# A change to a kernel

A Trainium2 kernel in Tile for eight cores. Each change is traced through the code before it is run; then its result is given, and at the end why.

## The inputs

From the reference program:

~~~python
D_MODEL = 2048
BATCH = 1
SEQ = 256
DEPTH = 1
GRID_W = 64
HEAD_DIM = 128
NA_HEADS = 8
NA_WIDTH = NA_HEADS * HEAD_DIM
NA_WIN_ROWS = 8
NA_WIN_COLS = 16
DIFF_HEADS = 4
DIFF_QK_DIM = HEAD_DIM
DIFF_V_DIM = 2 * HEAD_DIM
DIFF_QK_WIDTH = DIFF_HEADS * 2 * DIFF_QK_DIM
DIFF_WIDTH = DIFF_HEADS * DIFF_V_DIM
MIX_WIDTH = NA_WIDTH + DIFF_WIDTH
IN_WIDTH = 3 * NA_WIDTH + 2 * DIFF_QK_WIDTH + DIFF_WIDTH
D_FF = -(-8 * D_MODEL // (3 * 256)) * 256
REL_BUCKETS = 32
REL_MAX_DIST = 128
Q_BLOCK = 128
LN_EPS = 1e-5
DEEPNORM_ALPHA = (2.0 * DEPTH) ** 0.25
DEEPNORM_BETA = (8.0 * DEPTH) ** -0.25
kernel_name = "hybrid_natten_diffattn_deepnorm_encoder"
_drawn_inputs = setup_float32
def setup_float32(seed: int = 0) -> dict:
    key = jax.random.key(0)
    ks = jax.random.split(key, 20)
    f32 = jnp.float32
    beta = DEEPNORM_BETA
    col_scale = np.ones((IN_WIDTH,), dtype=np.float32)
    col_scale[2 * NA_WIDTH:3 * NA_WIDTH] = beta
    col_scale[IN_WIDTH - DIFF_WIDTH:] = beta
    w_in = jax.random.normal(ks[1], (DEPTH, D_MODEL, IN_WIDTH), f32) * (D_MODEL ** -0.5) * jnp.asarray(col_scale)
    return {
        'x': jax.random.normal(ks[0], (BATCH, SEQ, D_MODEL), f32),
        'ln_in_g': 1.0 + 0.02 * jax.random.normal(ks[2], (D_MODEL,), f32),
        'ln_in_b': 0.02 * jax.random.normal(ks[3], (D_MODEL,), f32),
        'w_in': w_in,
        'na_rpb': 0.1 * jax.random.normal(ks[4], (DEPTH, NA_HEADS, 2 * NA_WIN_ROWS - 1, 2 * NA_WIN_COLS - 1), f32),
        'lambda_q1': 0.1 * jax.random.normal(ks[5], (DEPTH, DIFF_QK_DIM), f32),
        'lambda_k1': 0.1 * jax.random.normal(ks[6], (DEPTH, DIFF_QK_DIM), f32),
        'lambda_q2': 0.1 * jax.random.normal(ks[7], (DEPTH, DIFF_QK_DIM), f32),
        'lambda_k2': 0.1 * jax.random.normal(ks[8], (DEPTH, DIFF_QK_DIM), f32),
        'diff_subln_g': 1.0 + 0.02 * jax.random.normal(ks[9], (DEPTH, DIFF_V_DIM), f32),
        'rel_bias_table': 0.1 * jax.random.normal(ks[10], (REL_BUCKETS, DIFF_HEADS), f32),
        'w_out': jax.random.normal(ks[11], (DEPTH, MIX_WIDTH, D_MODEL), f32) * (MIX_WIDTH ** -0.5) * beta,
        'ln1_g': 1.0 + 0.02 * jax.random.normal(ks[12], (DEPTH, D_MODEL), f32),
        'ln1_b': 0.02 * jax.random.normal(ks[13], (DEPTH, D_MODEL), f32),
        'w_gate': jax.random.normal(ks[14], (DEPTH, D_MODEL, D_FF), f32) * (D_MODEL ** -0.5) * beta,
        'w_up': jax.random.normal(ks[15], (DEPTH, D_MODEL, D_FF), f32) * (D_MODEL ** -0.5) * beta,
        'w_down': jax.random.normal(ks[16], (DEPTH, D_FF, D_MODEL), f32) * (D_FF ** -0.5) * beta,
        'ln2_g': 1.0 + 0.02 * jax.random.normal(ks[17], (DEPTH, D_MODEL), f32),
        'ln2_b': 0.02 * jax.random.normal(ks[18], (DEPTH, D_MODEL), f32),
    }
def setup_float32(seed=0):
    import zlib
    import numpy as np
    out = dict(_drawn_inputs(seed))
    spreads = {}
    factors = {'na_rpb': 32.744,
     'lambda_k2': 7.165,
     'diff_subln_g': 22.679,
     'ln1_g': 7.96,
     'ln1_b': 7.7,
     'ln2_g': 7.858,
     'ln2_b': 8.027}
    for name, (base, spread) in spreads.items():
        noise = np.random.default_rng([zlib.crc32(name.encode()), seed]).standard_normal(out[name].shape)
        drawn = base * np.exp(spread * noise) if base else spread * noise
        out[name] = __import__('jax').numpy.asarray(drawn.astype(out[name].dtype))
    for name, factor in factors.items():
        out[name] = (out[name] * factor).astype(out[name].dtype)
    return out
def setup_inputs():
    return {k: jnp.asarray(v).astype(jnp.bfloat16) for k, v in setup_float32(0).items()}
~~~

## The kernel

This version passes the check below.

~~~python
import numpy as np
import concourse.bass as bass
from concourse import mybir
BF = mybir.dt.bfloat16
F32 = mybir.dt.float32
ACTF = mybir.ActivationFunctionType
ALU = mybir.AluOpType
AX = mybir.AxisListType
SYNC = mybir.DependencyInfo(mybir.DependencyClass.Sync, mybir.DependencyReason.DATA)
ALPHA = 2.0 ** 0.25
LAM0 = 0.2
EPS = 1e-5
NEG = -1e30
GROUP = [list(range(8))]
HOLD = 25
def input_shard_spec():
    c = ("core_a", "core_b", "hbm")
    ab = ("core_a", "core_b")
    return {
        "x": (None, c, None),
        "na_rpb": (None, ab, None, None),
        "rel_bias_table": (None, ab),
        "w_out": (None, None, c),
        "w_gate": (None, None, ab),
        "w_up": (None, None, ab),
        "w_down": (None, None, c),
        "ln2_g": (None, c),
        "ln2_b": (None, c),
    }
def _bf16_consts():
    import ml_dtypes
    ident = np.eye(128, dtype=np.float32)
    c = np.arange(64)
    start = np.clip(c - 8, 0, 48)
    ok = (c[None, :] >= start[:, None]) & (c[None, :] < start[:, None] + 16)
    mask = np.tile(np.where(ok, 0.0, NEG).astype(np.float32), (2, 4))
    return np.concatenate([ident, mask], 1).astype(ml_dtypes.bfloat16)
def _onehot():
    import ml_dtypes
    delta = np.arange(512) - 255
    n = np.abs(delta)
    edges = np.array([1, 2, 3, 4, 5, 6, 7, 8, 12, 16, 23, 32, 46, 64, 91])
    b = np.searchsorted(edges, n, side="right") + 16 * (delta > 0)
    return (np.arange(32)[:, None] == b[None, :]).astype(ml_dtypes.bfloat16)
def kernel(tc, ins, outs):
    nc = tc.nc
    out = outs[0][0]
    v_, a_, t_, g_, s_ = nc.vector, nc.scalar, nc.tensor, nc.gpsimd, nc.sync
    blk_d = nc.inline_tensor(np.kron(np.eye(32), np.full((4, 4), 0.25)).astype(np.float32), name="blk_tbl")
    cst_d = nc.inline_tensor(_bf16_consts(), name="cst_tbl")
    oh_d = nc.inline_tensor(_onehot(), name="onehot_tbl")
    flag_d = nc.inline_tensor(
        np.array([[i % 2, 1 - i % 2] for i in range(8)], dtype=np.float32), name="flag_tbl"
    )
    pid = nc.sync.partition_id()
    pidv = nc.vector.partition_id()
    pidg = nc.gpsimd.partition_id()
    pidt = nc.tensor.partition_id()
    own = bass.ds((pidt % 2) * 128, 128)
    shr = bass.ds(128 - (pidt % 2) * 128, 128)
    with (
        tc.sbuf_pool(name="sb", bufs=1) as sb,
        tc.psum_pool(name="ps", bufs=8) as psp,
    ):
        def ps(dt=F32, n=512):
            return psp.tile([128, n], dt, tag="ps", name="ps")
        def tmp(shape, dt, nm, tag=None, bufs=None):
            if tag is None:
                return sb.tile(shape, dt, name=nm)
            return sb.tile(shape, dt, name=nm, tag=tag, bufs=bufs)
        hT = sb.tile([128, 4, 8, 128], BF, name="hT")
        hV = sb.tile([128, 16, 256], BF, name="hV")
        ug = sb.tile([128, 16, 258], BF, name="ug")
        wqkv = sb.tile([128, 12288], BF, name="wqkv", tag="big")
        wqk = wqkv[:, 0:8192].rearrange("p (k g c) -> p k g c", k=16, g=2)
        wv = wqkv[:, 8192:12288].rearrange("p (k c) -> p k c", k=16)
        wo = sb.tile([128, 16, 256], BF, name="wo")
        wg = sb.tile([128, 16, 512], BF, name="wg")
        wu = sb.tile([128, 16, 512], BF, name="wu")
        wgs = sb.tile([128, 16, 256], BF, name="wgs")
        wus = sb.tile([128, 16, 256], BF, name="wus")
        attall = [sb.tile([128, 8, 256], BF, name=f"attall{t}") for t in range(2)]
        stall = sb.tile([128, 8, 4], F32, name="stall")
        actall = [sb.tile([128, 8, 256], BF, name=f"actall{b}") for b in range(5)]
        actl = sb.tile([128, 8, 128], BF, name="actl")
        zall = [sb.tile([128, 8, 6], F32, name=f"zall{t}") for t in range(2)]
        fin = [sb.tile([128, 8, 256], BF, name=f"fin{t}") for t in range(2)]
        with tc.collective(
            replica_groups=GROUP,
            shared_outs=[x[:] for x in (hT, *attall, ug, stall, *actall, actl, *zall, *fin)],
            sems=26,
        ) as cc, tc.manual_schedule():
            sems = list(cc.sems)
            def gather(dst, src, pattern="R p f -> S p R f"):
                sem = sems.pop(0)
                inc = cc.remote_dma_broadcast_einops(dst, src, remote_sem=sem, repeat=pattern)
                cc.wait_inc(sem, inc, acquire=[dst])
            cst = sb.tile([128, 384], BF, name="cst")
            a_.dma_start(out=cst[:], in_=cst_d[:, :])
            ident, mask = cst[:, 0:128], cst[:, 128:384]
            xs = sb.tile([128, 512], BF, name="xs")
            s_.dma_start(out=xs[:], in_=ins["x"][0].rearrange("t (q f) -> (t q) f", q=4))
            blk = sb.tile([128, 128], F32, name="blk")
            a_.dma_start(out=blk[:], in_=blk_d[:, :])
            vrow = sb.tile([32, 128], BF, name="vrow")
            for i, nm in enumerate(("ln_in_g", "ln_in_b")):
                a_.dma_start(out=vrow[16 * i : 16 * i + 16, :], in_=ins[nm][:].rearrange("(k p) -> k p", p=128))
            ones_b = sb.tile([128, 512], BF, name="ones_b")
            v_.memset(ones_b[:], 1.0)
            basis = sb.tile([34, 512], BF, name="basis")
            v_.memset(basis[32:34, :], 0.0)
            g_.dma_start(out=basis[0:32, :], in_=oh_d[:, :])
            table = sb.tile([32, 1], BF, name="table")
            g_.dma_start(out=table[:], in_=ins["rel_bias_table"][:, :])
            g_.dma_start(
                out=basis[32:34, 48:496].rearrange("a (r c) -> a r c", c=64)[:, :, 0:31],
                in_=ins["na_rpb"][0][:, 4:11, :],
            )
            vrow2 = sb.tile([38, 128], BF, name="vrow2")
            for i, nm in enumerate(("ln1_g", "ln1_b")):
                g_.dma_start(out=vrow2[16 * i : 16 * i + 16, :], in_=ins[nm][0].rearrange("(k p) -> k p", p=128))
            lams = ("lambda_q1", "lambda_k1", "lambda_q2", "lambda_k2")
            flag = sb.tile([128, 2], F32, name="flag")
            loads = []
            def wload(o, i, depth=4):
                d = s_.dma_start(out=o, in_=i)
                if len(loads) >= depth:
                    tc.add_manual_dep(d.ins, loads[-depth].ins.name, SYNC, reason="pace")
                loads.append(d)
                return d
            foff = (pid % 2) * 896
            soff = (pid % 2) * 128 + 512
            off = (pid % 2) * 3072 + (pid // 2) * 256
            wflat = ins["w_in"][0].rearrange("(k p) c -> p k c", p=128)
            for j in range(4):
                for gi in range(2):
                    wload(wqk[:, j::4, gi, :], wflat[:, j::4, bass.ds(off + gi * 1024, 256)])
                    if (j, gi) == (0, 0):
                        s_.dma_start(out=flag[:], in_=flag_d[bass.ds(pid, 1), :].to_broadcast([128, 2]))
            for k in range(0, 16, 4):
                wload(wv[:, k : k + 4, :], wflat[:, k : k + 4, bass.ds(off + 2048, 256)])
            wof = ins["w_out"][0].rearrange("(k p) c -> p k c", p=128)
            for k in range(0, 16, 4):
                wload(wo[:, k : k + 4, :], wof[:, k : k + 4, :])
            wgf = ins["w_gate"][0].rearrange("(k p) c -> p k c", p=128)
            wuf = ins["w_up"][0].rearrange("(k p) c -> p k c", p=128)
            for k in range(0, 16, 4):
                wload(wg[:, k : k + 4, 0:256], wgf[:, k : k + 4, bass.ds(foff, 256)])
                wload(wu[:, k : k + 4, 0:256], wuf[:, k : k + 4, bass.ds(foff, 256)])
            for k in range(0, 16, 4):
                wload(wg[:, k : k + 4, 256:512], wgf[:, k : k + 4, bass.ds(foff + 256, 256)])
                wload(wu[:, k : k + 4, 256:512], wuf[:, k : k + 4, bass.ds(foff + 256, 256)])
            for k in range(0, 16, 4):
                wload(wgs[:, k : k + 4, :], wgf[:, k : k + 4, bass.ds(soff, 256)])
                wload(wus[:, k : k + 4, :], wuf[:, k : k + 4, bass.ds(soff, 256)])
            mhalf = sb.tile([128, 2], F32, name="mhalf")
            v_.memset(mhalf[:], -0.5)
            ones_f = sb.tile([128, 128], F32, name="ones_f")
            v_.memset(ones_f[:], 1.0)
            eps = sb.tile([128, 1], F32, name="eps")
            v_.memset(eps[:], EPS)
            co_a = sb.tile([128, 2, 2], F32, name="co_a")
            v_.memset(co_a[:, 0, 0:1], 1.0)
            warm = sb.tile([128, 1], F32, name="warm")
            a_.activation(warm[:], eps[:], ACTF.Sqrt)
            def heat(n, w=512):
                d = ps()
                for _ in range(n):
                    t_.matmul(d[:, 0:w], ones_b[:, 0:128], ones_b[:, 0:w], start=True, stop=True)
            heat(7)
            gbT = sb.tile([128, 32], F32, name="gbT")
            def rsqrt(out_, var, nm):
                sd = sb.tile([128, 1], F32, name="sd" + nm)
                a_.activation(sd[:], var, ACTF.Sqrt, bias=eps[:])
                return lambda: v_.reciprocal(out_, sd[:])
            lhs = sb.tile([34, 2], BF, name="lhs")
            bns = sb.tile([128, 6], F32, name="bns")
            v_.bn_stats(bns[:], xs[:])
            mq = sb.tile([128, 2], F32, name="mq")
            v_.bn_aggr(mq[:], bns[:])
            v_.scalar_tensor_tensor(mq[:, 1:2], mq[:, 0:1], mq[:, 0:1], mq[:, 1:2], ALU.mult, ALU.add)
            pm = ps()
            t_.matmul(pm[:, 0:2], blk[:], mq[:], start=True, stop=True)
            vp = ps(BF, 1024)
            t_.transpose(vp[:, 0:32], vrow[:], ident[0:32, 0:32])
            heat(2)
            mst = pm[:, 0:2]
            nv = sb.tile([128, 1], F32, name="nv")
            v_.tensor_scalar(nv[:], mst[:, 0:1], mst[:, 0:1], mst[:, 1:2], ALU.mult, ALU.subtract)
            v_.tensor_scalar(nv[:], nv[:], 0.0, None, ALU.min)
            sd0 = sb.tile([128, 1], F32, name="sd0")
            a_.activation(sd0[:], nv[:], ACTF.Sqrt, bias=eps[:], scale=-1.0)
            v_.tensor_copy(gbT[:], vp[:, 0:32])
            rs0 = sb.tile([128, 1], F32, name="rs0")
            v_.reciprocal(rs0[:], sd0[:])
            v_.tensor_scalar(xs[:], xs[:], mst[:, 0:1], rs0[:], ALU.subtract, ALU.mult)
            v_.tensor_scalar(lhs[0:32, :], table[:].to_broadcast([32, 2]), flag[0:32, 0:1], None, ALU.mult)
            v_.tensor_scalar(lhs[32:34, :], ident[32:34, 32:34], flag[32:34, 1:2], None, ALU.mult)
            trb = [ps(BF, 1024) for _ in range(4)]
            hp = [sb.tile([128, 128], BF, name=f"hp{j}") for j in range(4)]
            lastev = []
            for j in range(4):
                src = trb[j][:, 0:128]
                t_.transpose(src, xs[:, j * 128 : j * 128 + 128], ident)
            for j in (0, 1, 2, 3):
                src = trb[j][:, 0:128].rearrange("p (t q) -> p q t", q=4)
                hg0 = sb.tile([128, 4, 32], F32, name="hg0", tag="hg0", bufs=2)
                v_.tensor_tensor(hg0[:], src, gbT[:, j:16:4].unsqueeze(2).to_broadcast([128, 4, 32]), ALU.mult)
                lastev.append(v_.tensor_tensor(hp[j][:].rearrange("p (q t) -> p q t", q=4), hg0[:], gbT[:, 16 + j :: 4].unsqueeze(2).to_broadcast([128, 4, 32]), ALU.add))
                gather(hT[:, j], hp[j][:])
            for ld in loads[5:]:
                tc.add_manual_dep(ld.ins, lastev[3].ins.name, SYNC, reason="hold")
            heat(3)
            tp = ps()
            t_.matmul(tp[0:2, :], lhs[:], basis[:], start=True, stop=True)
            heat(4)
            g_.dma_start(out=vrow2[32:34, :], in_=ins["diff_subln_g"][0].rearrange("(k p) -> k p", p=128))
            for i in range(4):
                g_.dma_start(out=vrow2[34 + i : 35 + i, :], in_=ins[lams[i]][0:1, :])
            def hcol(k, t0=0, t1=8):
                return hT[:, k % 4, t0:t1, (k // 4) * 32 : (k // 4) * 32 + 32]
            qk = sb.tile([128, 4, 256], BF, name="qk")
            vT = sb.tile([128, 38], F32, name="vT")
            for j in range(4):
                v_.tensor_copy(hV[:, j::4, :].rearrange("p q (r t) -> p q r t", t=32), hT[:, j].rearrange("p r (q t) -> p q r t", t=32))
            trow = sb.tile([2, 512], BF, name="trow")
            toep = sb.tile([128, 2, 384], BF, name="toep")
            vp2 = ps(BF, 1024)
            pqk = [ps() for _ in range(4)]
            for n, k in enumerate((0, 4, 8, 12, 1, 5, 9, 13, 2, 6, 10, 14, 3, 7, 11, 15)):
                for i in range(4):
                    t_.matmul(pqk[i][:, 0:256], wqk[:, k, i // 2, (i % 2) * 128 : (i % 2) * 128 + 128], hcol(k), start=n == 0, stop=n == 15)
            t_.transpose(vp2[:, 0:38], vrow2[:], ident[0:38, 0:38])
            a_.copy(trow[:], tp[0:2, :])
            for i in range(2):
                base = trow[i : i + 1, 127:128]
                skew = bass.AP(base.tensor, base.offset, [list(base.ap[0]), [-1, 128], [1, 384]])
                g_.dma_start(out=toep[:, i], in_=skew)
            fm = sb.tile([128, 256], BF, name="fm")
            fl, nfl = flag[:, 0:1], flag[:, 1:2]
            v_.tensor_scalar(fm[:], mask, nfl, None, ALU.mult)
            def qkev(i):
                if i >= 2:
                    a_.copy(qk[:, i, :], pqk[i][:, 0:256])
                else:
                    v_.tensor_scalar(qk[:, i, :], pqk[i][:, 0:256], 128.0 ** -0.5, None, ALU.mult)
            rsc = sb.tile([128, 2], F32, name="rsc")
            v_.tensor_scalar(rsc[:, 0:1], fl, 1.0 / 256, None, ALU.mult)
            v_.tensor_scalar(rsc[:, 1:2], fl, EPS - 1.0, 1.0, ALU.mult, ALU.add)
            ah = sb.tile([128, 2, 256], F32, name="ah")
            g_.tensor_scalar(ah[:], hV[:, bass.ds(pidg * 2, 2), :], ALPHA, None, ALU.mult)
            bias = sb.tile([128, 2, 2, 256], BF, name="bias")
            for t in range(2):
                v_.tensor_tensor(bias[:, t], toep[:, :, 128 - 128 * t : 384 - 128 * t], fm[:].unsqueeze(1).to_broadcast([128, 2, 256]), ALU.add)
            v_.tensor_copy(co_a[:, 0, 1:2], fl)
            a_.activation(warm[:], eps[:], ACTF.Exp)
            for i in range(4):
                qkev(i)
            v_.tensor_copy(vT[:], vp2[:, 0:38])
            lp = sb.tile([128, 2], F32, name="lp")
            v_.tensor_tensor(lp[:], vT[:, 34:38:2], vT[:, 35:38:2], ALU.mult)
            gp = sb.tile([128, 2], F32, name="gp")
            v_.tensor_scalar(gp[:], vT[:, 32:34], 1.0 - LAM0, -1.0, ALU.mult, ALU.add)
            v_.tensor_scalar(gp[:], gp[:], fl, 1.0, ALU.mult, ALU.add)
            v_.tensor_copy(ug[:, :, 256], vT[:, 0:16])
            v_.tensor_copy(ug[:, :, 257], vT[:, 16:32])
            pv = [ps() for _ in range(2)]
            def vmm(lo, hi):
                for k in range(lo, hi):
                    for t in range(2):
                        t_.matmul(pv[t][:, 0:256], hV[:, k, t * 128 : t * 128 + 128], wv[:, k, :], start=k == 0, stop=k == 15)
            vmm(0, 5)
            lps = ps()
            t_.matmul(lps[:, 0:2], ones_f[:], lp[:], start=True, stop=True)
            le = sb.tile([128, 2], F32, name="le")
            a_.activation(le[:], lps[:, 0:2], ACTF.Exp)
            nlf = co_a[:, 1, 0:1]
            v_.tensor_tensor(nlf, le[:, 1:2], le[:, 0:1], ALU.subtract)
            v_.tensor_scalar(nlf, nlf, -LAM0, fl, ALU.add, ALU.mult)
            v_.tensor_tensor(co_a[:, 1, 1:2], nlf, nfl, ALU.add)
            e, sm = [], []
            for t in range(2):
                nmx = sb.tile([128, 2], F32, name=f"nmax{t}")
                e.append(sb.tile([128, 2, 256], BF, name=f"e{t}"))
                sm.append(sb.tile([128, 2], F32, name=f"sm{t}"))
                for i in range(2):
                    S = ps()
                    t_.matmul(S[:, 0:256], ident, bias[:, t, i], start=True, stop=False)
                    t_.matmul(S[:, 0:256], qk[:, i, t * 128 : t * 128 + 128], qk[:, 2 + i, :], start=False, stop=True)
                    v_.tensor_reduce(nmx[:, i : i + 1], S[:, 0:256], AX.X, ALU.max, negate=True)
                    a_.activation(e[t][:, i, :], S[:, 0:256], ACTF.Exp, bias=nmx[:, i : i + 1], accum_out=sm[t][:, i : i + 1])
            a_.activation(warm[:], sm[1][:, 1:2], ACTF.Sqrt)
            D = []
            for t in range(2):
                rs = sb.tile([128, 2], F32, name=f"rs{t}")
                v_.reciprocal(rs[:], sm[t][:])
                co = sb.tile([128, 2, 2], F32, name=f"co{t}")
                v_.tensor_tensor(co[:], co_a[:], rs[:].unsqueeze(2).to_broadcast([128, 2, 2]), ALU.mult)
                D.append(sb.tile([128, 2, 2, 128], BF, name=f"D{t}"))
                for i in range(2):
                    for j in range(2):
                        v_.tensor_scalar(D[t][:, i, j, :], ident, co[:, i, j : j + 1], None, ALU.mult)
            vmm(5, 14)
            vv = sb.tile([128, 2, 256], BF, name="vv")
            wt = [[sb.tile([128, 2, 128], BF, name=f"wt{t}{c}") for c in range(2)] for t in range(2)]
            pw = {}
            def wmm(t):
                for c in range(2):
                    pw[t, c] = ps()
                    for i in range(2):
                        t_.matmul(pw[t, c][:, 0:256], e[t][:, i, c * 128 : (c + 1) * 128], D[t][:, i].rearrange("p a b -> p (a b)"), start=i == 0, stop=i == 1)
            def wev(t, c, eng):
                eng(wt[t][c][:], pw[t, c][:, 0:256].rearrange("p (j q) -> p j q", j=2))
            wmm(0)
            wev(0, 0, v_.tensor_copy)
            wev(0, 1, a_.copy)
            vmm(14, 16)
            a_.copy(vv[:, 0, :], pv[0][:, 0:256])
            v_.tensor_copy(vv[:, 1, :], pv[1][:, 0:256])
            wmm(1)
            wev(1, 0, v_.tensor_copy)
            po = {}
            def pvmm(t):
                po[t] = ps()
                for j in range(2):
                    for c in range(2):
                        t_.matmul(po[t][:, j * 128 : (j + 1) * 128], wt[t][c][:, j, :], vv[:, c, j * 128 : (j + 1) * 128], start=c == 0, stop=c == 1)
            pvmm(0)
            heat(1, 256)
            sq = [sb.tile([128, 256], BF, name=f"sq{t}") for t in range(2)]
            ssq = [sb.tile([128, 1], F32, name=f"ssq{t}") for t in range(2)]
            pob = [sb.tile([128, 256], BF, name=f"pob{t}") for t in range(2)]
            rt = [sb.tile([128, 2], F32, name=f"rt{t}") for t in range(2)]
            dr = [sb.tile([128, 128], BF, name=f"dr{t}") for t in range(2)]
            att = [sb.tile([128, 2, 128], BF, name=f"att{t}") for t in range(2)]
            wev(1, 1, a_.copy)
            for t in range(2):
                if t == 1:
                    pvmm(1)
                    heat(1, 256)
                a_.activation(sq[t][:], po[t][:, 0:256], ACTF.Square, accum_out=ssq[t][:])
                a_.activation(rt[t][:, 0:1], ssq[t][:], ACTF.Sqrt, bias=rsc[:, 1:2], scale=rsc[:, 0:1])
            def diag(t):
                v_.reciprocal(rt[t][:, 1:2], rt[t][:, 0:1])
                v_.tensor_scalar(dr[t][:], ident, rt[t][:, 1:2], None, ALU.mult)
            v_.tensor_copy(pob[0][:], po[0][:, 0:256])
            diag(0)
            v_.tensor_copy(pob[1][:], po[1][:, 0:256])
            for t in range(2):
                heat(2, 256)
                pr = [ps(), ps()]
                for j in range(2):
                    t_.matmul(pr[j][:, 0:128], pob[t][:, j * 128 : (j + 1) * 128], dr[t][:], start=True, stop=True)
                if t == 1:
                    heat(6, 256)
                ev = v_.tensor_scalar(att[t][:, 0, :], pr[0][:, 0:128], gp[:, 0:1], None, ALU.mult)
                gather(attall[t][:, :, 0:128], att[t][:, 0, :])
                lastatt = a_.activation(att[t][:, 1, :], pr[1][:, 0:128], ACTF.Copy, scale=gp[:, 1:2])
                gather(attall[t][:, :, 128:256], att[t][:, 1, :])
                if t == 0:
                    diag(1)
            g1o = sb.tile([128, 2, 3], F32, name="g1o")
            v_.tensor_copy(g1o[:, :, 0], vT[:, bass.ds(pidv * 2, 2)])
            v_.tensor_scalar(g1o[:, :, 1], vT[:, bass.ds(pidv * 2, 2)], ALPHA, None, ALU.mult)
            v_.tensor_scalar(g1o[:, :, 2], vT[:, bass.ds(pidv * 2 + 16, 2)], ALPHA, None, ALU.mult)
            ahg = sb.tile([128, 2, 256], F32, name="ahg")
            for c in range(2):
                v_.tensor_scalar(ahg[:, c, :], ah[:, c, :], g1o[:, c, 0:1], None, ALU.mult)
            heat(3, 256)
            a_.activation(warm[:], rt[1][:, 0:1], ACTF.Silu)
            us = sb.tile([128, 2, 256], BF, name="us")
            usq = sb.tile([128, 2, 256], BF, name="usq")
            ugv = ug[:].rearrange("p (r c) f -> p r c f", c=2)
            for t in range(2):
                ts = slice(t * 128, (t + 1) * 128)
                ugs = sb.tile([128, 2, 128], BF, name=f"ugs{t}")
                pu = [ps(), ps()]
                for j in range(2):
                    for c in range(2):
                        for r in range(8):
                            kc = (r % 2) * 8 + (r // 2) * 2 + j
                            t_.matmul(pu[c][:, 0:128], wo[:, kc, c * 128 : (c + 1) * 128], attall[t][:, r, j * 128 : (j + 1) * 128], start=j == 0 and r == 0, stop=j == 1 and r == 7)
                for c in range(2):
                    v_.scalar_tensor_tensor(ugs[:, c, :], pu[c][:, 0:128], g1o[:, c, 0:1], ahg[:, c, ts], ALU.mult, ALU.add)
                    gather(ugv[:, :, c, ts], ugs[:, c, :])
                for c in range(2):
                    lastus = v_.tensor_tensor(us[:, c, ts], pu[c][:, 0:128], ah[:, c, ts], ALU.add)
                    a_.activation(usq[:, c, ts], us[:, c, ts], ACTF.Square)
            for n, ld in enumerate(loads[HOLD:]):
                tc.add_manual_dep(ld.ins, (lastatt if n < 2 else lastus).ins.name, SYNC, reason="hold")
            KORD = tuple(range(0, 16, 2)) + tuple(range(1, 16, 2))
            def mm_block(p, w, lo, hi, part=slice(0, 16)):
                for n, k in list(enumerate(KORD))[part]:
                    t_.matmul(p[:, lo:hi], w(k), ug[:, k, lo:hi], start=n == 0, stop=n == 15)
            pg0, pu0 = ps(), ps()
            mm_block(pg0, lambda k: wg[:, k, 0:128], 0, 128)
            mm_block(pu0, lambda k: wu[:, k, 0:128], 0, 128)
            st = sb.tile([128, 2, 2], F32, name="st")
            pst = ps()
            for t in range(2):
                for s, src in enumerate((us, usq)):
                    for c in range(2):
                        t_.matmul(pst[:, 2 * t + s : 2 * t + s + 1], src[:, c, t * 128 : t * 128 + 128], ones_b[:, 0:1], start=c == 0, stop=c == 1)
            lastst = v_.tensor_scalar(st[:].rearrange("p t s -> p (t s)"), pst[:, 0:4], 1.0 / 2048, None, ALU.mult)
            gather(stall[:], st[:].rearrange("p t s -> p (t s)"))
            mm_block(pg0, lambda k: wg[:, k, 0:128], 128, 258)
            mm_block(pu0, lambda k: wu[:, k, 0:128], 128, 258)
            mm = sb.tile([128, 2, 2], F32, name="mm")
            v_.tensor_reduce(mm[:].rearrange("p t s -> p (t s)"), stall[:].rearrange("p r s -> p s r"), AX.X, ALU.add)
            msq = sb.tile([128, 2], F32, name="msq")
            v_.tensor_tensor(msq[:], mm[:, :, 0], mm[:, :, 0], ALU.mult)
            var1 = sb.tile([128, 2], F32, name="var1")
            v_.tensor_tensor(var1[:], mm[:, :, 1], msq[:], ALU.subtract)
            ve1 = sb.tile([128, 2], F32, name="ve1")
            v_.tensor_scalar(ve1[:], var1[:], 0.0, EPS, ALU.max, ALU.add)
            rs1 = sb.tile([128, 2], F32, name="rs1")
            g_.tensor_tensor(rs1[:], ve1[:], mhalf[:], ALU.pow)
            nmh = sb.tile([128, 2], BF, name="nmh")
            v_.tensor_scalar(nmh[:], mm[:, :, 0], -1.0, None, ALU.mult)
            nml = sb.tile([128, 2, 2], F32, name="nml")
            v_.tensor_copy(nml[:, 0], nmh[:])
            v_.scalar_tensor_tensor(nml[:, 1], mm[:, :, 0], -1.0, nmh[:], ALU.mult, ALU.subtract)
            Dm = sb.tile([128, 2, 2, 128], BF, name="Dm")
            for z in range(2):
                for t in range(2):
                    v_.tensor_scalar(Dm[:, z, t, :], ident, nml[:, z, t : t + 1], None, ALU.mult)
            rsh = sb.tile([128, 2], BF, name="rsh")
            v_.tensor_copy(rsh[:], rs1[:])
            rsl = sb.tile([128, 2, 2], F32, name="rsl")
            v_.tensor_copy(rsl[:, 0], rsh[:])
            v_.tensor_tensor(rsl[:, 1], rs1[:], rsh[:], ALU.subtract)
            Dr = sb.tile([128, 2, 2, 128], BF, name="Dr")
            for z in range(2):
                for t in range(2):
                    v_.tensor_scalar(Dr[:, z, t, :], ident, rsl[:, z, t : t + 1], None, ALU.mult)
            def mm_pair(b):
                pg, pu = ps(), ps()
                for p, w in ((pg, wg), (pu, wu)):
                    mm_block(p, lambda k: w[:, k, b * 128 : (b + 1) * 128], 0, 258)
                return pg, pu
            pg1, pu1 = ps(), ps()
            mm_block(pg1, lambda k: wg[:, k, 128:256], 0, 258)
            mm_block(pu1, lambda k: wu[:, k, 128:256], 0, 258, slice(0, 8))
            pb = ps()
            for z in range(2):
                t_.matmul(pb[:, 256:512], ones_b[:, 0:128], Dm[:, z].rearrange("p a b -> p (a b)"), start=z == 0, stop=z == 1)
            for z in range(2):
                t_.matmul(pb[:, 0:256], ones_b[:, 0:128], Dr[:, z].rearrange("p a b -> p (a b)"), start=z == 0, stop=z == 1)
            bc = sb.tile([128, 512], F32, name="bc")
            a_.copy(bc[:], pb[:])
            rs1b, nmu1 = bc[:, 0:256], bc[:, 256:512]
            mm_block(pu1, lambda k: wu[:, k, 128:256], 0, 258, slice(8, 16))
            h1T = sb.tile([128, 2, 256], BF, name="h1T")
            hm = sb.tile([128, 2, 256], F32, name="hm")
            hg = sb.tile([128, 2, 256], F32, name="hg")
            g_.tensor_tensor(hm[:], us[:], nmu1.unsqueeze(1).to_broadcast([128, 2, 256]), ALU.add)
            g_.tensor_tensor(hg[:], hm[:], rs1b.unsqueeze(1).to_broadcast([128, 2, 256]), ALU.mult)
            for c in range(2):
                g_.tensor_scalar(h1T[:, c, :], hg[:, c, :], g1o[:, c, 1:2], g1o[:, c, 2:3], ALU.mult, ALU.add)
            def unfold(p, n=256, nm=None):
                cs = sb.tile([128, 2], F32, name="cs", tag="cs", bufs=6)
                a_.copy(cs[:], p[:, n : n + 2])
                u = sb.tile([128, 256], F32, name="unf", tag="unf", bufs=3)
                v_.scalar_tensor_tensor(u[:, 0:n], nmu1 if nm is None else nm, cs[:, 0:1], p[:, 0:n], ALU.mult, ALU.add)
                return u[:, 0:n], cs
            def scaled(u, rs):
                n = u.shape[-1]
                w = sb.tile([128, 256], F32, name="unw", tag="unw", bufs=3)
                v_.tensor_tensor(w[:, 0:n], u, rs, ALU.mult)
                return w[:, 0:n]
            def act_block(pg, pu, dst, n=256, rs=None, nm=None):
                rs = rs1b if rs is None else rs
                ug_, gcs = unfold(pg, n, nm)
                uu_, ucs = unfold(pu, n, nm)
                gw = scaled(ug_, rs)
                uw = scaled(uu_, rs)
                sg = sb.tile([128, 256], F32, name="sg", tag="sg", bufs=2)
                a_.activation(sg[:, 0:n], gw, ACTF.Silu, bias=gcs[:, 1:2])
                act = sb.tile([128, 256], BF, name="act", tag="act", bufs=3)
                v_.scalar_tensor_tensor(act[:, 0:n], uw, ucs[:, 1:2], sg[:, 0:n], ALU.add, ALU.mult)
                gather(dst, act[:, 0:n])
            act_block(pg0, pu0, actall[0][:])
            wd6 = sb.tile([128, 5, 8, 256], BF, name="wd6", tag="big")
            wds = sb.tile([128, 4, 256], BF, name="wds")
            wdf = ins["w_down"][0].rearrange("(h f) c -> h f c", f=1408)
            for b in range(5):
                for m in range(2):
                    f0 = b * 128 + 896 * m - (640 * m if b == 4 else 0)
                    wload(wd6[:, b, m::2], wdf[:, f0 : f0 + 128, :].rearrange("h p c -> p h c"))
            wload(wds[:], wdf[:, 640:768, :].rearrange("h p c -> p h c"))
            gb2 = sb.tile([128, 2, 256], BF, name="gb2")
            for i, nm in enumerate(("ln2_g", "ln2_b")):
                wload(gb2[:, i, :], ins[nm][:, :].to_broadcast([128, 256]))
            for b in range(1, 6):
                if b < 4:
                    pg, pu = (pg1, pu1) if b == 1 else mm_pair(b)
                    act_block(pg, pu, actall[b][:])
                elif b == 4:
                    pg, pu = ps(), ps()
                    for p, w in ((pg, wgs), (pu, wus)):
                        mm_block(p, lambda k: w[:, k, own], 0, 258)
                    act_block(pg, pu, actall[b][:])
                else:
                    pg, pu = ps(), ps()
                    for p, w in ((pg, wgs), (pu, wus)):
                        for n, k in enumerate(KORD):
                            t_.matmul(p[:, 0:130], w[:, k, shr], um[:, k, :], start=n == 0, stop=n == 15)
                    act_block(pg, pu, actl[:], 128, bm[:, 0, :], bm[:, 1, :])
                if b == 1:
                    um = sb.tile([128, 16, 130], BF, name="um")
                    v_.tensor_copy(um[:, :, 0:128], ug[:, :, bass.ds((pidv % 2) * 128, 128)])
                    v_.tensor_copy(um[:, :, 128:130], ug[:, :, 256:258])
                    bm = sb.tile([128, 2, 128], F32, name="bm")
                    v_.tensor_copy(bm[:], bc[:].rearrange("p (s q) -> p s q", s=2)[:, :, bass.ds((pidv % 2) * 128, 128)])
            a_.activation(warm[:], eps[:], ACTF.Sqrt)
            outs0 = []
            outv = out.rearrange("(a p) (r c) -> p a r c", p=128, r=8)
            for t in range(2):
                ts = slice(t * 128, (t + 1) * 128)
                py = ps()
                for b in range(6):
                    for r in range(8 if b < 5 else 4):
                        if b < 5:
                            t_.matmul(py[:, 0:256], actall[b][:, r, ts], wd6[:, b, r, :], start=b == 0 and r == 0, stop=False)
                        else:
                            t_.matmul(py[:, 0:256], actl[:, 2 * r + t, :], wds[:, r, :], start=False, stop=r == 3)
                    if b == 0:
                        for c in range(2):
                            t_.matmul(py[:, c * 128 : (c + 1) * 128], h1T[:, c, ts], ident, start=False, stop=False)
                zb = sb.tile([128, 6], F32, name=f"zb{t}")
                zst = v_.bn_stats(zb[:], py[:, 0:256])
                gather(zall[t][:], zb[:])
                zm = sb.tile([128, 2], F32, name=f"zm{t}")
                v_.bn_aggr(zm[:], zall[t][:])
                zr = sb.tile([128, 1], F32, name=f"zr{t}")
                recip = rsqrt(zr[:], zm[:, 1:2], f"z{t}")
                zg = sb.tile([128, 256], F32, name=f"zg{t}", tag="zg", bufs=2)
                v_.scalar_tensor_tensor(zg[:], py[:, 0:256], zm[:, 0:1], gb2[:, 0, :], ALU.subtract, ALU.mult)
                recip()
                zo = sb.tile([128, 256], BF, name=f"zo{t}")
                v_.scalar_tensor_tensor(zo[:], zg[:], zr[:, 0:1], gb2[:, 1, :], ALU.mult, ALU.add)
                np_ = 32 if t else 128
                for p0 in range(0, 128, np_):
                    gather(fin[t][p0 : p0 + np_], zo[p0 : p0 + np_, :])
                    if t == 0:
                        for q0 in (0, 64):
                            outs0.append(s_.dma_start(out=outv[q0 : q0 + 64, 0], in_=fin[0][q0 : q0 + 64]))
                    else:
                        (s_ if p0 % 64 == 0 else a_).dma_start(out=outv[p0 : p0 + np_, t], in_=fin[t][p0 : p0 + np_])
            tc.add_manual_dep(outs0[1].ins, zst.ins.name, SYNC, reason="hold")
~~~

## The check

Each version is built for the chip and then run in the instruction-level simulator with its race detector on. The run must end, and the outputs must be finite and agree with the reference within bounds. A version can fail by a data race, a semaphore race, a deadlock, NaN or inf, wrong values, a read of memory that it has not written, or a refusal by the build. The simulator fills memory that was never written with NaN and refuses most reads of bytes that still belong to an earlier tile. Tile gives a tile its slot at its first write; tiles of one tag take their slots in the order in which the code first writes them, while other ready work may be reordered; a deadlock over slots is found when the kernel is built.

## Change 1, to the kernel above

~~~diff
--- before.py
+++ after.py
@@ -285,10 +285,10 @@
                 sm.append(sb.tile([128, 2], F32, name=f"sm{t}"))
                 for i in range(2):
                     S = ps()
-                    t_.matmul(S[:, 0:256], ident, bias[:, t, i], start=True, stop=False)
-                    t_.matmul(S[:, 0:256], qk[:, i, t * 128 : t * 128 + 128], qk[:, 2 + i, :], start=False, stop=True)
-                    v_.tensor_reduce(nmx[:, i : i + 1], S[:, 0:256], AX.X, ALU.max, negate=True)
-                    a_.activation(e[t][:, i, :], S[:, 0:256], ACTF.Exp, bias=nmx[:, i : i + 1], accum_out=sm[t][:, i : i + 1])
+                    t_.matmul(S[:, 0:256], qk[:, i, t * 128 : t * 128 + 128], qk[:, 2 + i, :], start=True, stop=True)
+                    nl = sb.tile([128, 256], F32, name="nl", tag="nl", bufs=4)
+                    v_.tensor_tensor_reduce(nl[:], S[:, 0:256], bias[:, t, i], -1.0, 3e38, ALU.add, ALU.min, nmx[:, i : i + 1])
+                    a_.activation(e[t][:, i, :], nl[:], ACTF.Exp, bias=nmx[:, i : i + 1], scale=-1.0, accum_out=sm[t][:, i : i + 1])
             a_.activation(warm[:], sm[1][:, 1:2], ACTF.Sqrt)
             D = []
             for t in range(2):
~~~

### Trace

1. The diff has one hunk, in the score loop over `t` and `i`.
   - Removed: the `ident` by `bias[:, t, i]` matmul into `S`.
   - The q·k matmul now has `start=True, stop=True`.
   - New tile `nl`: [128,256] F32, tag `nl`, bufs=4.
   - `tensor_reduce` becomes `tensor_tensor_reduce`, which reads `S` and `bias` and writes `nl` and `nmx`.
   - The Exp now reads `nl`, with `scale=-1.0`. No semaphore changes.

2. Does the lone matmul start cleanly? The trips are (t,i) = (0,0), (0,1), (1,0), (1,1). Each takes a fresh `ps` tile, which is one bank, and writes columns 0:256. `start=True` overwrites, so no stale partial sum is added. `stop` comes on the same instruction, and nothing later accumulates into `S`.

3. Is the arithmetic the same? Taking the operands as scale -1.0, initial value 3e38, op0 add and op1 min, `nl = -(S + bias)` and `nmx = min(nl) = -max(S + bias)`. Exp then computes `exp(-nl + nmx) = exp(S + bias - max)`, as before. A masked entry has `nl` near 1e30, below 3e38 and finite, and its exponential is 0. Each row keeps unmasked columns, so the minimum is an ordinary value. The printed lines do not define the operand order, but the values given fit this reading.

4. Are the operands legal? `S` is in PSUM and `bias[:, t, i]` is a 256-element BF16 run in SBUF. The Trainium skill's PSUM page allows a VectorE instruction at most one tensor input from PSUM, and there is exactly one. Both outputs are F32 in SBUF. There are not two SBUF tensor inputs, so the different-quadrant hazard does not apply.

5. Are the moved reads ordered? `bias` is written by the earlier `v_.tensor_tensor` for both `t`. `nl` is written whole before Exp reads it, and Tile tracks that VectorE to ScalarE dependency and the one through `nmx`. Four `nl` tiles on four slots never recycle, so no release can block. `S` now has one reader, and its release follows that.

6. Does `nl` fit? It takes 256·4 = 1024 bytes, times 4 = 4096 bytes per partition. The pool holds the weights and gather buffers all at once, so the sum is formed in bytes, with small tiles rounded to 32.

7. Tiles declared before the collective:
   - `hT` 8192, `hV` 8192, `ug` 8256, tag `big` 24576 (`wd6` at 20480 shares it), `wo` 8192.
   - `wg` and `wu` 32768, `wgs` and `wus` 16384, `attall` 8192, `stall` 128.
   - `actall` 20480, `actl` 2048, `zall` 384, `fin` 8192.
   - Sum: 145984.

8. Later tiles, running total:
   - `cst` through `rs0`, small ones included: 5888.
   - `hp` 1024 and `hg0` 1024: 7936. `qk` 2048, `vT` 160, `trow` 1024, `toep` 1536, `fm` 512, `rsc` 32: 13248.
   - `ah` and `bias` 4096, then `lp`, `gp`, `le` 96 and `nmax` 64: 17504. `e` 2048, `sm`, `rs1`, `co` 160, `D` 2048: 21760.
   - `vv` 1024, `wt` 2048, `sq` 1024, `ssq` 64, `pob` 1024, `rt` 64, `dr` 512, `att` 1024: 28544.
   - `g1o` 32, `ahg` 2048, `us` and `usq` 2048, `ugs` 1024: 33696. Statistics 256, `Dm` and `Dr` 2048: 36000, and one further 32-byte tile makes 36032.
   - `bc` 2048, `h1T` 1024, `hm` and `hg` 4096, `cs` 192: 43392.
   - `unf` and `unw` 6144, `sg` 2048, `act` 1536: 53120.
   - `wds` 2048, `gb2` 1024, `um` 4160, `bm` 1024: 61376. Final statistics 256, `zg` 2048, `zo` 1024: 64704.

9. Correction to the statistics line in step 8: `st`, `mm`, `msq`, `var1`, `ve1`, `nmh`, `nml`, `rsh` and `rsl` are nine tiles, 288 bytes. That is the further 32, so 36032 and 64704 stand.

10. The total before the change is 145984 + 64704 = 210688. The Trainium skill's SBUF page gives 224 KiB less a 16 KiB descriptor scratch, about 208 KiB or 212992 bytes. The passing kernel has 2304 bytes to spare. With `nl` the total is 214784, which is 1792 over. Two slots would have fitted; four do not.

11. Data flow and arithmetic hold. The excess of 1792 bytes is met first, when the pool is laid out, before any instruction runs. The remaining doubt is that the page states the limit as approximate. The forecast is a build refusal for lack of SBUF space.

Verdict before the run: the build refuses it (chance of passing: 27 in 100).

### Result

The version was refused by the build.

~~~text
ValueError: Not enough space for pool "sb" with 209.75 kb per partition, max_allocated=0 in MemoryType.SB. There was 207.8740234375 kb per partition left
Pool allocated at kernel.py:75
~~~

## Trying a fix

Step 10 found it: its 214784 bytes are the message's 209.75 kb for pool "sb". The 207.8740234375 kb left are 212863 bytes, so the real excess is 1921. Two slots fewer of tag `nl` return 2048, keeping the F32 sum; one fewer returns only 1024.

~~~diff
--- before.py
+++ after.py
@@ -287,5 +287,5 @@
                     S = ps()
                     t_.matmul(S[:, 0:256], qk[:, i, t * 128 : t * 128 + 128], qk[:, 2 + i, :], start=True, stop=True)
-                    nl = sb.tile([128, 256], F32, name="nl", tag="nl", bufs=4)
+                    nl = sb.tile([128, 256], F32, name="nl", tag="nl", bufs=2)
                     v_.tensor_tensor_reduce(nl[:], S[:, 0:256], bias[:, t, i], -1.0, 3e38, ALU.add, ALU.min, nmx[:, i : i + 1])
                     a_.activation(e[t][:, i, :], nl[:], ACTF.Exp, bias=nmx[:, i : i + 1], scale=-1.0, accum_out=sm[t][:, i : i + 1])
~~~

The pool falls to 212736 bytes, 207.75 kb, leaving 127 bytes. The new risk is slot reuse: the third and fourth `nl` wait for the first and second Exp. Those Exps need only earlier `nl` and `nmx` writes, so no cycle forms. The operand order of `tensor_tensor_reduce` remains the main doubt, since the refusal came before any numerical run. Chance of passing: 85 in 100.

The patched version passed the check.

The run confirms that two slots of `nl` fit and that the arithmetic agrees with the reference within bounds; the patched version was not run on a chip. The patch cures the fault and keeps the whole rewrite. It gives up two buffers, so the third and fourth `nl` wait for the first and second Exp. Another place is the tag `unf` or `unw`, whose three 1024-byte slots are first written later.

## Why change 1 failed

Each tag of a pool, without `offset=`, takes its slots times its largest tile for as long as the pool is open, here the whole kernel, on every partition, whether or not the tiles are live at the same time. The rule comes from the way tags share slots, and the refusal bears it out. Before the change the scores stayed in PSUM, where `tensor_reduce` and the Exp read them, so they took no SBUF, and 2175 bytes were free. The Trainium skill's SBUF page gives about 208 KiB usable after the descriptor scratch; the space left here is 129 bytes below an exact 208 KiB.

On a chip. The build refuses this version, so no program exists and nothing reaches a chip.

The trace in hindsight. The forecast was right. Step 10 decided it, on the tally of steps 7 to 9. Step 10 is false in taking "212992 bytes" as the limit: hence "2304 bytes to spare" should be 2175, and "1792 over" should be 1921. Step 11 repeats the false "excess of 1792 bytes". "Two slots would have fitted" holds, and the patched version confirms it. The result settles the doubt about the approximate limit. Step 3 rests on a guess about the operand order of `tensor_tensor_reduce`; the refusal does not test it, but the pass of the patched version agrees with it.

To carry over. When a change adds a tile under a new tag to a nearly full SBUF pool, add up every tag in bytes as slots times the largest tile, and compare with the space really left. A tile that reuses an existing tag adds nothing if it is no larger than the largest tile of that tag and the slot count stays the same.
